# A change to a kernel

A Trainium2 kernel in Tile. Each change is traced through the code before it is run; then its result is given, and at the end why.

## The inputs

From the reference program:

~~~python
D_MODEL = 2048
BATCH = 1
SEQ = 256
DEPTH = 2
N_A_LAYERS = DEPTH // 2
N_B_LAYERS = DEPTH - N_A_LAYERS
GLA_HEADS = 4
GLA_DK = D_MODEL // 2
GLA_DV = D_MODEL
GLA_HK = GLA_DK // GLA_HEADS
GLA_HV = GLA_DV // GLA_HEADS
GATE_RANK = 16
GATE_TAU = 16.0
GLA_CHUNK = 64
GLA_IN = 2 * GLA_DK + 2 * GLA_DV + GATE_RANK
DIFF_HEADS = 8
DIFF_HD = D_MODEL // DIFF_HEADS // 2
Q_BLOCK = 128
LAMBDA_INIT_STD = 0.1
REL_BUCKETS = 32
REL_MAX_EXACT = REL_BUCKETS // 2
REL_MAX_DIST = 128
D_FF = ((8 * D_MODEL // 3 + 255) // 256) * 256
EPS = 1e-6
kernel_name = "yoco_gla_diffattn_hybrid"
_drawn_inputs = setup_inputs
def setup_inputs(seed: int = 0) -> dict:
    key = jax.random.key(seed)
    ks = jax.random.split(key, 24)
    f32 = jnp.float32
    def nrm(k, shape, scale):
        return jax.random.normal(k, shape, f32) * scale
    def gain(k, shape):
        return 1.0 + 0.05 * jax.random.normal(k, shape, f32)
    return {
        "x": nrm(ks[0], (BATCH, SEQ, D_MODEL), 1.0),
        "rel_bias_table": nrm(ks[1], (REL_BUCKETS, DIFF_HEADS), 0.5),
        "kv_norm_g": gain(ks[2], (D_MODEL,)),
        "w_kv": nrm(ks[3], (D_MODEL, 2 * D_MODEL), D_MODEL ** -0.5),
        "gla_w_in": nrm(ks[4], (N_A_LAYERS, D_MODEL, GLA_IN), D_MODEL ** -0.5),
        "gla_w_fgate": nrm(ks[5], (N_A_LAYERS, GATE_RANK, GLA_DK), GATE_RANK ** -0.5),
        "gla_b_fgate": nrm(ks[6], (N_A_LAYERS, GLA_DK), 0.1),
        "gla_norm_g": gain(ks[7], (N_A_LAYERS, GLA_HV)),
        "gla_w_out": nrm(ks[8], (N_A_LAYERS, GLA_DV, D_MODEL), GLA_DV ** -0.5),
        "diff_w_q": nrm(ks[9], (N_B_LAYERS, D_MODEL, D_MODEL), D_MODEL ** -0.5),
        "diff_lam_q1": nrm(ks[10], (N_B_LAYERS, DIFF_HD), LAMBDA_INIT_STD),
        "diff_lam_k1": nrm(ks[11], (N_B_LAYERS, DIFF_HD), LAMBDA_INIT_STD),
        "diff_lam_q2": nrm(ks[12], (N_B_LAYERS, DIFF_HD), LAMBDA_INIT_STD),
        "diff_lam_k2": nrm(ks[13], (N_B_LAYERS, DIFF_HD), LAMBDA_INIT_STD),
        "diff_subln_g": gain(ks[14], (N_B_LAYERS, 2 * DIFF_HD)),
        "diff_w_out": nrm(ks[15], (N_B_LAYERS, D_MODEL, D_MODEL), D_MODEL ** -0.5),
        "pre_mix_g": gain(ks[16], (DEPTH, D_MODEL)),
        "post_mix_g": gain(ks[17], (DEPTH, D_MODEL)),
        "pre_ffn_g": gain(ks[18], (DEPTH, D_MODEL)),
        "post_ffn_g": gain(ks[19], (DEPTH, D_MODEL)),
        "ffn_w_gate_up": nrm(ks[20], (DEPTH, D_MODEL, 2 * D_FF), D_MODEL ** -0.5),
        "ffn_w_down": nrm(ks[21], (DEPTH, D_FF, D_MODEL), D_FF ** -0.5),
    }
def setup_inputs(seed=0):
    import zlib
    import numpy as np
    out = dict(_drawn_inputs(seed))
    spreads = {}
    factors = {}
    for name, (base, spread) in spreads.items():
        noise = np.random.default_rng([zlib.crc32(name.encode()), seed]).standard_normal(out[name].shape)
        drawn = base * np.exp(spread * noise) if base else spread * noise
        out[name] = __import__('jax').numpy.asarray(drawn.astype(out[name].dtype))
    for name, factor in factors.items():
        out[name] = (out[name] * factor).astype(out[name].dtype)
    return out
~~~

## The kernel

This version passes the check below. Parts that the changes do not touch are left out, as marked.

~~~python
import math
from contextlib import ExitStack
import numpy as np
import concourse.bass as bass
import concourse.tile as tile
from concourse import mybir
from concourse._compat import with_exitstack
from concourse.masks import make_identity
F32 = mybir.dt.float32
F32R = mybir.dt.float32r
U8 = mybir.dt.uint8
AF = mybir.ActivationFunctionType
ALU = mybir.AluOpType
AX = mybir.AxisListType
P = 128
D = 2048
SEQ = 256
KT = D // P
C = 512
D_FF = 5632
GLA_HEADS = 4
GLA_DK = 1024
GATE_RANK = 16
GATE_TAU = 16.0
CHUNK = 64
DIFF_HEADS = 8
DIFF_HD = 128
REL_BUCKETS = 32
REL_MAX_EXACT = 16
REL_MAX_DIST = 128
# ... lines 31 to 51 stand in the diff
    block("gla_w_lr", 0)
    for h in range(GLA_HEADS):
        for name in ("gla_w_k", "gla_w_q"):
            block(name, 2 * h)
            block(name, 2 * h + 1)
    for h in range(GLA_HEADS):
        chunk("gla_w_v", h)
        if h + 1 < GLA_HEADS:
            chunk("gla_w_r", h + 1)
    for c in range(4):
        chunk("gla_w_out", c)
    ffn(0)
    for c in range(4):
        chunk("w_v", c)
    for name in ("w_k", "diff_w_q"):
        for n in range(KT):
            block(name, n)
    for c in range(4):
# ... lines 70 to 75 stand in the diff
    def part(self, kt, n, sl, which):
        tile, k = self.tiles[kt // 8], kt % 8
        return tile[:, k : k + n, which, sl]
    def hi(self, kt, sl=slice(None)):
# ... lines 80 to 87 stand in the diff
        def pool(name, **kw):
            return ctx.enter_context(tc.tile_pool(name=name, bufs=1, **kw))
        self.const = pool("const")
        self.big = pool("big")
        self.ring = pool("ring")
# ... lines 93 to 101 stand in the diff
        self.pool_lo = set()
        self.cap = 2
        self.ident = self.const.tile([P, P], F32, tag="ident", name="ident")
# ... lines 105 to 114 stand in the diff
        return self.const.tile([P, w], F32, tag=f"stat{w}", name=self.uid("st"), bufs=8)
    def keep(self, name, w=1):
        return self.const.tile([P, w], F32, tag=name, name=name)
    def whole(self, i, shape, name, dt=F32):
        return self.big.tile(shape, dt, tag=f"big{i}", name=name)
    def pair(self, i, what):
        return Split([self.whole(2 * i + j, [P, KT // 2, 2, SEQ], f"{what}_{j}", F32R) for j in range(2)])
    def urgent(self, fn):
        def run(*a):
            with self.tc.high_priority():
                fn(*a)
        return run
    def defer(self, ticks, fn):
        self.later.append([ticks, fn])
    def tick(self):
        for e in self.later:
            e[0] -= 1
        due = [e for e in self.later if e[0] <= 0]
        self.later = [e for e in self.later if e[0] > 0]
# ... lines 134 to 166 stand in the diff
    def free(self):
        self.n_free += 1
        self.cap += self.n_free >= 8
        self.pump()
    def mm_act(self, ps, aT, b, s, wp, ns):
        nc = self.nc
        whi, wlo = wp
        for j in range(2):
            kt = 2 * s + j
            ah = aT.hi(kt, slice(b * P, (b + 1) * P))
            al = aT.lo(kt, slice(b * P, (b + 1) * P))
            rh = whi[:, j * C : (j + 1) * C]
            rl = wlo[:, j * C : (j + 1) * C]
            nc.tensor.matmul(ps, ah, rh, start=(kt == 0), stop=False)
            nc.tensor.matmul(ps, ah, rl, start=False, stop=False)
            nc.tensor.matmul(ps, al, rh, start=False, stop=(kt == 2 * ns - 1))
    def chunk_act(self, aT, w, n, ns, evac, s0=0, head=0, tail=0, hook=None):
        ps = [self.acc(), self.acc()]
        subs = {}
        for s in range(head):
            subs[s] = self.take(w, (n, s0 + s))
            self.mm_act(ps[0], aT, 0, s, subs[s], ns)
            self.tick()
        for s in range(head):
            self.mm_act(ps[1], aT, 1, s, subs[s], ns)
            self.free()
            self.tick()
        for s in range(head, ns - tail):
            wp = self.take(w, (n, s0 + s))
            for b in range(2):
                self.mm_act(ps[b], aT, b, s, wp, ns)
                if s == ns - 1:
                    evac(b, ps[b])
                if hook:
                    hook(s, b)
                if b:
                    self.free()
                self.tick()
        if not tail:
            return
        for s in range(ns - tail, ns):
            subs[s] = self.take(w, (n, s0 + s))
            self.mm_act(ps[0], aT, 0, s, subs[s], ns)
            self.tick()
        evac(0, ps[0])
        for s in range(ns - tail, ns):
            self.mm_act(ps[1], aT, 1, s, subs[s], ns)
# ... lines 214 to 219 stand in the diff
        for s in range(2):
            whi, wlo = self.take(w, (n, s))
            for k in range(8):
                kt = 8 * s + k
                lh = whi[:, k * P : (k + 1) * P]
                ll = wlo[:, k * P : (k + 1) * P]
                nc.tensor.matmul(ps, lh, aT.both(kt), start=(kt == 0), stop=False)
                nc.tensor.matmul(ps[:, SEQ:], ll, aT.hi(kt), start=False, stop=(kt == KT - 1))
                if k == 3:
                    self.tick()
            self.free()
            if s == 0:
                self.tick()
        evac(ps)
    def summed(self, out, p=P):
        def evac(ps):
            half = self.scratch()[:p, :SEQ]
            self.nc.scalar.copy(half, ps[:p, SEQ:])
            self.nc.vector.tensor_tensor(out=out, in0=ps[:p, :SEQ], in1=half, op=ALU.add)
        return evac
    def split_T(self, dst, kt0, src, b):
        nc = self.nc
        tp = self.tp()
        for j in range(4):
            nc.tensor.transpose(tp[:, j, :], src[:, j * P : (j + 1) * P], self.ident)
        hi, lo = (dst.part(kt0, 4, slice(b * P, (b + 1) * P), i) for i in range(2))
        nc.scalar.copy(hi, tp)
        nc.vector.tensor_tensor(out=lo, in0=tp, in1=hi.bitcast(F32), op=ALU.subtract)
    def rstd(self, ss, n, w, out=None):
# ... lines 249 to 251 left out
        if w > 1:
            nc.vector.tensor_reduce(out=st[:, 0:1], in_=ss[:, : w - 1], axis=AX.X, op=ALU.add)
            nc.vector.tensor_scalar(
                out=st[:, 3:4], in0=st[:, 0:1], scalar1=1.0 / n, scalar2=EPS, op0=ALU.mult, op1=ALU.add
            )
            rest = st[:, 3:4]
        nc.vector.tensor_scalar(
            out=st[:, 1:2], in0=ss[:, w - 1 : w], scalar1=1.0 / n, scalar2=rest, op0=ALU.mult, op1=ALU.add
        )
        out = st[:, 2:3] if out is None else out
        nc.gpsimd.tensor_tensor(out=out, in0=st[:, 1:2], in1=self.mhalf, op=ALU.pow)
        return out
    def square(self, src, acc):
# ... lines 265 to 271 stand in the diff
        nc = self.nc
        tp = self.tp()
        for j in range(4):
            nc.tensor.transpose(tp[:, j, :], xc[:, j * P : (j + 1) * P], self.ident)
        hi, lo = (dst.part(4 * c, 4, slice(b * P, (b + 1) * P), i) for i in range(2))
        g = [self.gcols[:, gi * KT + 4 * c + j : gi * KT + 4 * c + j + 1] for j in range(4)]
        for j in range(4):
            nc.scalar.activation(hi[:, j, :], tp[:, j, :], AF.Copy, scale=g[j])
        for j in range(4):
            nc.vector.scalar_tensor_tensor(
                out=lo[:, j, :], in0=tp[:, j, :], scalar=g[j], in1=hi[:, j, :].bitcast(F32),
                op0=ALU.mult, op1=ALU.subtract,
            )
    def x_square(self, ss, b, c):
        self.square(self.x[:, b, c * C : (c + 1) * C], ss[:, c : c + 1])
    def row_rstd(self, rs, name):
        nc = self.nc
        ps = self.tp()
        for b in range(2):
            dg = self.scratch()
            nc.vector.tensor_scalar(out=dg[:, :P], in0=self.ident, scalar1=rs[b], scalar2=None, op0=ALU.mult)
            nc.tensor.matmul(ps[:, b, :], self.ones, dg[:, :P], start=True, stop=True)
        r = self.const.tile([P, SEQ], F32, tag="row_rstd", name=name)
        nc.scalar.copy(r, ps[:, :2, :].rearrange("p b t -> p (b t)"))
        return r
    def add_norm(self, fgs, b, ss):
        nc = self.nc
        rs = self.rstd(ss, D, 4)
        def pieces():
            for c, fg in enumerate(fgs):
                xc = self.x[:, b, c * C : (c + 1) * C]
                nc.vector.scalar_tensor_tensor(out=xc, in0=fg, scalar=rs, in1=xc, op0=ALU.mult, op1=ALU.add)
                yield xc
        return pieces()
    def setup(self):
# ... lines 307 to 310 left out
        def load_x(b, c):
            sl = slice(c * C, (c + 1) * C)
            nc.sync.dma_start(self.x[:, b, sl], t["x"][b * P : (b + 1) * P, sl])
# ... lines 314 to 339 left out
    def setup_diff(self):
# ... lines 341 to 359 left out
        ps = self.acc()
# ... lines 361 to 371 left out
    def gla_decays(self, e, decs, glr, h):
# ... lines 373 to 379 left out
        t1, t2 = self.scratch(), self.scratch()
        for j in range(2):
            bias = self.bf[:, 2 * h + j : 2 * h + j + 1]
            sl = slice(j * SEQ, (j + 1) * SEQ)
# ... lines 384 to 387 left out
        nc.scalar.activation(t1, t1, AF.Exp, scale=-1.0)
# ... lines 389 to 407 left out
        for i, (src, sc) in enumerate(((t1, 1.0), (t1, -1.0), (t2, 1.0))):
# ... lines 409 to 414 left out
    def gla_k(self, e, dec, kp, ki, kc, kx):
# ... lines 416 to 430 left out
        for j in range(2):
            nc.vector.tensor_scalar(
                out=kx[:, j, :CHUNK], in0=kc[:, j, :CHUNK], scalar1=dec[:, j, 1:2], scalar2=None, op0=ALU.mult
            )
    def gla_q(self, e, dec, qp, qd, qx):
        nc = self.nc
        dec = dec.rearrange("p (j c) -> p j c", j=2)
        nc.vector.scalar_tensor_tensor(
            out=qd.rearrange("p j t -> p (j t)"), in0=qp, scalar=1.0 / 16.0, in1=e[:, 0, :],
            op0=ALU.mult, op1=ALU.mult,
        )
        nc.scalar.copy(qx[:, :, :CHUNK], qd[:, :, P : P + CHUNK])
        for j in range(2):
            nc.vector.tensor_scalar(
                out=qx[:, j, CHUNK:], in0=qd[:, j, P + CHUNK :], scalar1=dec[:, j, 2:3], scalar2=None, op0=ALU.mult
            )
    def gla_att(self, at, ki, kc, qd, kx, qx):
        nc = self.nc
        for b in range(2):
            sl = slice(b * P, (b + 1) * P)
            ap = self.acc()
            for i, kk in enumerate((ki, kc)):
                for j in range(2):
                    nc.tensor.matmul(
                        ap[:, i * P : (i + 1) * P], kk[:, j, sl], qd[:, j, sl], start=(j == 0), stop=(j == 1)
                    )
            nc.gpsimd.memset(at[:, b, :], 0.0)
            for i in range(2):
                cs = slice(i * CHUNK, (i + 1) * CHUNK)
                nc.vector.copy_predicated(
                    at[:, b, cs], self.tri[:, cs], ap[:, i * (P + CHUNK) : i * (P + CHUNK) + CHUNK]
                )
        xp = self.acc()
        for j in range(2):
            nc.tensor.matmul(xp[:, :P], kx[:, j, :], qx[:, j, :], start=(j == 0), stop=(j == 1))
# ... lines 466 to 477 stand in the diff
                nc.scalar.activation(sr[:, b, :], ps, AF.Silu, scale=rs[b])
                nc.vector.tensor_tensor(out=sr[:, b, :], in0=sr[:, b, :], in1=gn, op=ALU.mult)
            def evac(b, ps):
                self.defer(1 if h else 3, lambda: gated(b, ps))
            self.chunk_act(hT, "gla_w_r", h, 8, evac, hook=hook)
            return sr
        ss = [self.stat(), self.stat()]
        def first_x(s, b):
            c = s // 2
            if s % 2 == 0:
                if c < 3:
                    self.scaled_T(hT, b, c + 1, self.x[:, b, (c + 1) * C : (c + 2) * C], 0)
            else:
                self.x_square(ss[b], b, c)
            if s == 7 and b:
                rs.extend(self.rstd(ss[b], D, 4, self.keep(f"rs_mix0_{b}")) for b in range(2))
                nc.sync.dma_start(self.wf, t["gla_w_fgate"])
                nc.sync.dma_start(self.bf, t["gla_b_fgate"])
                nc.sync.dma_start(gn, t["gla_norm_g"].partition_broadcast(P))
        for b in range(2):
            self.scaled_T(hT, b, 0, self.x[:, b, :C], 0)
            self.tick()
        srs = [r_chunk(0, first_x)]
        self.defer(3, lambda: setattr(self, "row_r", self.row_rstd(rs, "row_rstd_mix0")))
        glr = s3[:GATE_RANK, 5, :SEQ]
        self.block_w(hT, "gla_w_lr", 0, self.summed(glr, GATE_RANK))
        nc.vector.tensor_tensor(out=glr, in0=glr, in1=self.row_r[:GATE_RANK, :], op=ALU.mult)
        exps = [s2[:, 3 * i : 3 * i + 3, :] for i in range(2)]
        def two(i, n):
            return s3[:, i, : 2 * n].rearrange("p (j t) -> p j t", j=2)
        ki, kc, qd, kx, qx = two(0, SEQ), two(1, SEQ), two(2, SEQ), two(3, P), two(4, P)
        ats = [gp.tile([P, 3, P], F32, tag=f"at{h}", name=f"at{h}") for h in range(GLA_HEADS)]
# ... lines 510 to 533 left out
        oT = []
        for h in range(GLA_HEADS):
            v = s5[:, 4:6, :]
            def evac(b, ps):
# ... lines 538 to 541 left out
            def att_v(h=h):
                os = []
                for b in range(2):
# ... lines 545 to 552 left out
                    os.append((o, ss))
                def normed():
                    for b, (o, ss) in enumerate(os):
                        nc.vector.scalar_tensor_tensor(
                            out=s5[:, 6 + b, :], in0=o, scalar=self.rstd(ss, C, 1), in1=srs[h][:, b, :],
                            op0=ALU.mult, op1=ALU.mult,
                        )
                self.defer(3, normed)
            def out_T(h=h):
                for b in range(2):
                    self.split_T(oT[0], 4 * h, s5[:, 6 + b, :], b)
            self.defer(4, att_v)
            self.defer(9, out_T)
            if h + 1 < GLA_HEADS:
                srs.append(r_chunk(h + 1))
        return oT[0]
    def proj_out(self, aT, w, post, after, name):
        nc = self.nc
        ss = [self.stat(), self.stat()]
        f = []
        for c in range(4):
            g = self.gain(post, c)
            def evac(b, ps):
                if not f:
                    f.append(self.whole(5, [P, 2, D], name))
                nc.vector.tensor_tensor(out=f[0][:, b, c * C : (c + 1) * C], in0=ps, in1=g, op=ALU.mult)
                self.square(ps, ss[b][:, c : c + 1])
# ... lines 580 to 609 stand in the diff
                    fc = f[:, b, c * C : (c + 1) * C]
                    if gidx == 0:
                        nc.scalar.copy(fc, ps)
                        return
# ... lines 614 to 626 stand in the diff
        ctx = {}
        bias = dp.tile([P, SEQ], F32, tag="bias", name=f"bias{h}", bufs=2)
        src = self.bias_dram[h]
        nc.sync.dma_start(bias, bass.AP(tensor=src.tensor, offset=src.offset + 127, ap=[[383, P], [1, SEQ]]))
        def scores():
            ctx["s"] = []
            for b in range(2):
                n = P * (b + 1)
                sp = self.acc()
# ... lines 636 to 640 left out
                s = dp.tile([P, 2, n], F32, tag=f"s{b}", name=f"s{h}_{b}")
                nc.vector.tensor_tensor(
                    out=s, in0=sp3, in1=bias[:, None, SEQ - n :].to_broadcast([P, 2, n]), op=ALU.add
# ... lines 644 to 650 left out
                ctx["s"].append((s, st))
        def combine():
            for s, st in ctx["s"]:
                nc.vector.reciprocal(st[:, 4:6], st[:, 2:4])
                nc.vector.tensor_tensor(out=st[:, 6:7], in0=st[:, 5:6], in1=self.neg_lam, op=ALU.mult)
                nc.vector.tensor_scalar(
                    out=s[:, 1, :], in0=s[:, 1, :], scalar1=st[:, 6:7], scalar2=None, op0=ALU.mult
                )
                nc.vector.scalar_tensor_tensor(
                    out=s[:, 0, :], in0=s[:, 0, :], scalar=st[:, 4:5], in1=s[:, 1, :], op0=ALU.mult, op1=ALU.add
                )
        def a_T():
            tpa = self.tp()
            for b, (s, _) in enumerate(ctx["s"]):
                for kb in range(b + 1):
                    nc.tensor.transpose(tpa[:, b + kb, :], s[:, 0, kb * P : (kb + 1) * P], self.ident)
            ctx["aT"] = dp.tile([P, 3, P], F32, tag="aT", name=f"aT{h}")
            nc.scalar.copy(ctx["aT"], tpa[:, :3, :])
        def att_v():
            ctx["o"] = []
            for b in range(2):
                o = self.acc()
                for kb in range(b + 1):
                    nc.tensor.matmul(
                        o[:, :SEQ], ctx["aT"][:, b + kb, :], v[:, kb, h * SEQ : (h + 1) * SEQ],
                        start=(kb == 0), stop=(kb == b),
                    )
                ss = self.stat()
                self.square(o[:, :SEQ], ss[:, 0:1])
                ctx["o"].append((o, ss))
# ... lines 681 to 687 stand in the diff
                ctx["og"].append(og)
        def out_T():
            tpo = self.tp()
            for b in range(2):
                for j in range(2):
                    nc.tensor.transpose(tpo[:, 2 * j + b, :], ctx["og"][b][:, j * P : (j + 1) * P], self.ident)
            hi, lo = (oT.part(2 * h, 2, slice(None), i) for i in range(2))
            tpo2 = tpo.rearrange("p (j b) t -> p j (b t)", j=2)
            nc.scalar.copy(hi, tpo2)
            nc.vector.tensor_tensor(out=lo, in0=tpo2, in1=hi.bitcast(F32), op=ALU.subtract)
        for subs, fn in ((3, scores), (6, combine), (9, a_T), (11, att_v), (13, normed), (14, out_T)):
            self.defer(subs, fn)
    def norm_to(self, dst, gi, rs, name):
        def after(b, xs):
            xc = []
            ss = self.stat()
            for c in range(4):
                self.defer(1 + c // 2, self.urgent(lambda: xc.append(next(xs))))
                self.defer(CHAIN[c], self.urgent(lambda c=c: self.scaled_T(dst, b, c, xc[c], gi)))
                self.defer(11 + c // 2, lambda c=c: self.x_square(ss, b, c))
            self.defer(13, lambda: rs.append(self.rstd(ss, D, 4, self.keep(f"{name}{b}"))))
        return after
    def run(self):
        nc, tc, t = self.nc, self.tc, self.t
        self.setup()
        self.pool_lo.update(range(1, 8, 2))
        hT = self.pair(0, "h_mix0")
        rs = []
        with tc.tile_pool(name="gla", bufs=1) as gp:
# ... lines 717 to 726 stand in the diff
            def after(b, xs):
                if b == 0:
                    hkv.append(self.pair(0, "h_kv"))
# ... lines 730 to 736 stand in the diff
            def q_norm(b, c):
                self.scaled_T(hq, b, c, self.x[:, b, c * C : (c + 1) * C], 3)
            for c in range(4):
                def evac(b, ps):
                    nc.scalar.activation(v[:, b, c * C : (c + 1) * C], ps, AF.Identity, scale=rs_kv[b])
                self.chunk_act(hkv[0], "w_v", c, 8, evac, head=SKEW if c == 0 else 0)
                if c == 0:
                    for i in range(8):
                        self.defer(16 + 5 * i, lambda i=i: q_norm(i // 4, i % 4))
            kT = self.whole(4, [P, KT, SEQ], "k_sh")
            row = self.row_rstd(rs_kv, "row_rstd_kv")
            for i in range(KT // 2):
                for j in range(2):
                    self.block_w(hkv[0], "w_k", 2 * i + j, self.summed(kT[:, 2 * i + j, :]))
                    if j == 0:
                        self.tick()
                kp = kT[:, 2 * i : 2 * i + 2, :]
                nc.vector.tensor_tensor(
                    out=kp, in0=kp, in1=row[:, None, :].to_broadcast([P, 2, SEQ]), op=ALU.mult
                )
                self.tick()
            oT = self.pair(0, "diff_oT")
            for h in range(DIFF_HEADS):
                q = dp.tile([P, 2, SEQ], F32, tag="q", name=f"q{h}", bufs=2)
                for j in range(2):
                    self.block_w(hq, "diff_w_q", 2 * h + j, self.summed(q[:, j, :]))
                    if j == 0:
                        self.tick()
                nc.vector.scalar_tensor_tensor(
                    out=q, in0=q, scalar=DIFF_HD ** -0.5,
                    in1=row[:, None, :].to_broadcast([P, 2, SEQ]), op0=ALU.mult, op1=ALU.mult,
                )
                self.diff_stages(dp, oT, q, kT, v, h)
# ... lines 770 to 789 stand in the diff
def _act(w):
    k, n = w.shape
    return w.reshape(k // 256, 2, P, n // C, C).transpose(3, 0, 2, 1, 4).reshape(n // C, k // 256, P, 1024)
def _wst(w):
    k, n = w.shape
    return w.reshape(2, 8, P, n // P, P).transpose(3, 0, 2, 1, 4).reshape(n // P, 2, P, 1024)
def _onehot():
# ... lines 797 to 804 left out
def _layout(inp):
    a = {k: np.asarray(v) for k, v in inp.items()}
    wi = a["gla_w_in"][0]
    lr = np.concatenate([wi[:, 6144:6160], np.zeros((D, P - GATE_RANK), wi.dtype)], axis=1)
    row = lambda v: v.reshape(-1, v.shape[-1])
    return {
        "x": a["x"][0],
        "gcols": np.concatenate(
            [
                v.reshape(KT, P).T
# ... lines 815 to 820 left out
        "w_k": _wst(a["w_kv"][:, :D]),
# ... lines 822 to 862 left out
~~~

## The check

Each version is built for the chip and then run in the instruction-level simulator with its race detector on. The run must end, and the outputs must be finite and agree with the reference within bounds. A version can fail by a data race, a semaphore race, a deadlock, NaN or inf, wrong values, a read of memory that it has not written, or a refusal by the build. The simulator fills memory that was never written with NaN and refuses most reads of bytes that still belong to an earlier tile. Tile gives a tile its slot at its first write; tiles of one tag take their slots in the order in which the code first writes them, while other ready work may be reordered; a deadlock over slots is found when the kernel is built.

## Change 1, to the kernel above

~~~diff
--- before.py
+++ after.py
@@ -31,21 +31,32 @@
 EPS = 1e-6
 NEG = -1.0e30
 LAMBDA_INIT = 0.8 - 0.6 * math.exp(-0.3 * 1)
-FF_GROUPS = ((0, 1, 2), (3, 4, 5, 6), (7, 8, 9, 10))
+FF_GROUPS = ((0, 1), (2, 3, 4), (5, 6, 7), (8, 9, 10))
+FAST = (0, 3, 6)
 SKEW = 7
 CHAIN = (3, 4, 5, 6)
-NRAW, NRING = 4, 9
+NRAW, NRING = 5, 9
 def weight_stream():
     out = []
     def chunk(name, n, ns=8, s0=0):
-        out.extend((name, (n, s0 + s)) for s in range(ns))
+        out.extend((name, (n, s0 + s), "plain") for s in range(ns))
     def block(name, n):
-        out.extend((name, (n, s)) for s in range(2))
+        out.extend((name, (n, s), "plain") for s in range(2))
+    def duo(name, n1, n2):
+        for s in range(8):
+            if s in FAST:
+                out.extend((name, (n1, n2, s), kind) for kind in ("a", "c", "d", "b"))
+            else:
+                out.append((name, (n1, s), "plain"))
+                out.append((name, (n2, s), "plain"))
     def ffn(i):
         for grp in FF_GROUPS:
             for c in grp:
-                chunk(f"w_gu{i}", c)
-                chunk(f"w_gu{i}", 11 + c)
+                if c == 0:
+                    chunk(f"w_gu{i}", c)
+                    chunk(f"w_gu{i}", 11 + c)
+                else:
+                    duo(f"w_gu{i}", c, 11 + c)
             for c in range(4):
                 chunk(f"w_d{i}", c, 2 * len(grp), 2 * grp[0])
     chunk("gla_w_r", 0)
@@ -70,6 +81,15 @@
         chunk("diff_w_out", c)
     ffn(1)
     return out
+def load_list(stream):
+    out = []
+    for name, idx, kind in stream:
+        if kind == "plain":
+            out.append((name, idx))
+        elif kind == "a":
+            n1, n2, s = idx
+            out.extend([(name, (n1, s)), (name, (n2, s))])
+    return out
 class Split:
     def __init__(self, tiles):
         self.tiles = tiles
@@ -80,8 +100,23 @@
         return self.part(kt, 1, sl, 0)[:, 0, :]
     def lo(self, kt, sl=slice(None)):
         return self.part(kt, 1, sl, 1)[:, 0, :]
+    def tokens(self, kt, b):
+        sl = slice(b * P, (b + 1) * P)
+        return self.hi(kt, sl), self.lo(kt, sl)
     def both(self, kt):
         return self.tiles[kt // 8][:, kt % 8, :, :].rearrange("p w t -> p (w t)")
+class Forms:
+    def __init__(self, fast, diff):
+        self.f, self.d = fast, diff
+        self.plain = [k for k in range(KT) if k // 2 not in FAST]
+    def fast(self, i, which):
+        return tuple(self.f[:, i, p, which, :] for p in range(2))
+    def diff(self, kt):
+        d, i = self.place(kt)
+        return tuple(d[:, i, p, :] for p in range(2))
+    def place(self, kt):
+        i, n = self.plain.index(kt), self.d[0].shape[1]
+        return (self.d[0], i) if i < n else (self.d[1], i - n)
 class Trunk:
     def __init__(self, ctx, tc, t):
         self.ctx, self.tc, self.nc, self.t = ctx, tc, tc.nc, t
@@ -93,9 +128,12 @@
         self.hs = pool("hs")
         self.psum = pool("psum", space=bass.MemoryType.PSUM)
         self.dram = pool("dram", space=bass.MemoryType.DRAM)
-        self.n = 0
+        self.n = self.n_acc = self.n_tp = 0
+        self.seven = False
         self.later = []
         self.stream = weight_stream()
+        self.loads = load_list(self.stream)
+        self.n_used = self.n_done = 0
         self.subs = {}
         self.raws = {}
         self.n_dma = self.n_conv = self.n_take = self.n_free = 0
@@ -105,10 +143,14 @@
     def uid(self, s):
         self.n += 1
         return f"{s}_{self.n}"
+    def bank(self, i, name, shape):
+        return self.psum.tile(shape, F32, tag=f"bank{i}", name=self.uid(name))
     def acc(self):
-        return self.psum.tile([P, C], F32, tag="acc", name=self.uid("acc"), bufs=6)
+        self.n_acc += 1
+        return self.bank(self.n_acc % 6, "acc", [P, C])
     def tp(self):
-        return self.psum.tile([P, 4, P], F32, tag="tp", name=self.uid("tp"), bufs=2)
+        self.n_tp += 1
+        return self.bank(7 if self.seven else 6 + self.n_tp % 2, "tp", [P, 4, P])
     def scratch(self):
         return self.hs.tile([P, C], F32, tag="hs", name=self.uid("hs"), bufs=3)
     def stat(self, w=4):
@@ -134,33 +176,60 @@
         for e in due:
             e[1]()
     def load(self):
-        name, idx = self.stream[self.n_dma]
+        name, idx = self.loads[self.n_dma]
         raw = self.ring.tile([P, 1024], F32, tag="raw", name=self.uid("raw"), bufs=NRAW)
         self.nc.sync.dma_start(raw, self.t[name][idx])
         self.raws[self.n_dma] = raw
         self.n_dma += 1
+    def raw(self):
+        if self.n_dma == self.n_used:
+            self.load()
+        self.n_used += 1
+        return self.raws.pop(self.n_used - 1)
+    def split(self, src, pool=False):
+        nc = self.nc
+        w = src.shape[-1]
+        tag, bufs = ("", NRING) if w == 1024 else ("5", 1)
+        hi = self.ring.tile([P, w], F32R, tag="hi" + tag, name=self.uid("hi"), bufs=bufs)
+        nc.scalar.copy(hi, src)
+        lo = self.ring.tile([P, w], F32R, tag="lo" + tag, name=self.uid("lo"), bufs=bufs)
+        eng = nc.gpsimd if pool else nc.vector
+        eng.tensor_tensor(out=lo, in0=src, in1=hi.bitcast(F32), op=ALU.subtract)
+        return hi, lo
+    def sums(self):
+        nc = self.nc
+        r1, r2 = self.pending
+        t2 = self.ring.tile([P, C], F32, tag="sum", name=self.uid("sum"), bufs=1)
+        def add(out, in0, in1):
+            nc.vector.tensor_tensor(out=out, in0=in0, in1=in1, op=ALU.add)
+        add(r1[:, :C], r1[:, :C], r2[:, :C])
+        add(r2[:, :C], r2[:, :C], r2[:, C:])
+        add(t2, r1[:, :C], r2[:, C:])
+        add(r1[:, C:], t2, r1[:, C:])
+        self.pending = r1, r2, t2
     def convert(self):
-        nc = self.nc
         n = self.n_conv
-        if self.n_dma == n:
-            self.load()
-        raw = self.raws.pop(n)
-        hi = self.ring.tile([P, 1024], F32R, tag="hi", name=self.uid("hi"), bufs=NRING)
-        nc.scalar.copy(hi, raw)
-        lo = self.ring.tile([P, 1024], F32R, tag="lo", name=self.uid("lo"), bufs=NRING)
-        eng = nc.gpsimd if n in self.pool_lo else nc.vector
-        eng.tensor_tensor(out=lo, in0=raw, in1=hi.bitcast(F32), op=ALU.subtract)
-        self.subs[n] = (hi, lo)
+        kind = self.stream[n][2]
+        self.n_done += kind in ("plain", "c", "b")
+        if kind == "plain":
+            self.subs[n] = self.split(self.raw(), n in self.pool_lo)
+        elif kind == "a":
+            self.pending = self.raw(), self.raw()
+            self.subs[n] = self.split(self.pending[0])
+        else:
+            if kind == "c":
+                self.sums()
+            self.subs[n] = self.split(self.pending["cbd".index(kind)])
         self.n_conv += 1
     def pump(self):
         n = len(self.stream)
         while self.n_conv < min(n, self.n_free + NRING, self.n_take + self.cap):
             self.convert()
-            while self.n_dma < min(n, self.n_conv + NRAW):
+            while self.n_dma < min(len(self.loads), self.n_done + NRAW):
                 self.load()
-    def take(self, name, idx):
+    def take(self, name, idx, kind="plain"):
         n = self.n_take
-        assert self.stream[n] == (name, idx), (self.stream[n], name, idx)
+        assert self.stream[n] == (name, idx, kind), (self.stream[n], name, idx, kind)
         self.n_take += 1
         self.pump()
         return self.subs.pop(n)
@@ -214,6 +283,86 @@
             self.free()
             self.tick()
         evac(1, ps[1])
+    def triple(self, ps, a, w, j, first, last):
+        nc = self.nc
+        ah, al = a
+        wh, wl = (t[:, j * C : (j + 1) * C] for t in w)
+        nc.tensor.matmul(ps, ah, wh, start=first, stop=False)
+        nc.tensor.matmul(ps, ah, wl, start=False, stop=False)
+        nc.tensor.matmul(ps, al, wh, start=False, stop=last)
+    def duo_act(self, aT, forms, w, n1, n2, early, late):
+        self.seven = True
+        ps = [self.bank(i, "acc", [P, C]) for i in range(7)]
+        for s in range(8):
+            k1, k2 = 2 * s, 2 * s + 1
+            if s in FAST:
+                f = FAST.index(s)
+                plan = {
+                    "a": ((0, (k1, 0)), (1, (k2, 0))),
+                    "c": ((4, (f, 0)), (3, (k2, 1))),
+                    "d": ((5, (f, 1)),),
+                    "b": ((6, (f, 2)), (2, (f, 3))),
+                }
+                first, last = s == FAST[0], s == FAST[-1]
+                for kind, prods in plan.items():
+                    wp = self.take(w, (n1, n2, s), kind)
+                    for j, (bank, (i, which)) in enumerate(prods):
+                        plain = kind == "a" or bank == 3
+                        a = aT.tokens(i, which) if plain else forms.fast(i, which)
+                        stop = last and bank in (0, 5, 6)
+                        self.triple(ps[bank], a, wp, j, first, stop)
+                    self.free()
+                    if kind != "d":
+                        self.tick()
+                if last:
+                    early(ps)
+                continue
+            for n, pair in ((n1, ((1, 0), (3, 1))), (n2, ((4, 1), (2, 2)))):
+                wp = self.take(w, (n, s))
+                for bank, which in pair:
+                    for j in range(2):
+                        a = forms.diff(k1 + j) if which == 2 else aT.tokens(k1 + j, which)
+                        self.triple(ps[bank], a, wp, j, False, s == 7 and j == 1)
+                    if s == 7:
+                        late(bank, ps)
+                    if bank in (2, 3):
+                        self.free()
+                    self.tick()
+        self.seven = False
+    def build_forms(self, aT, fast, diff, temp):
+        nc = self.nc
+        forms = Forms(fast, diff)
+        def op(out, in0, in1, how):
+            nc.vector.tensor_tensor(out=out, in0=in0, in1=in1, op=how)
+        def split(dst, src):
+            hi, lo = dst
+            nc.scalar.copy(hi, src)
+            op(lo, src, hi.bitcast(F32), ALU.subtract)
+        def fast_step(i):
+            k1 = 2 * FAST[i]
+            hi, lo = (aT.part(k1, 2, slice(None), p).bitcast(F32) for p in range(2))
+            r = temp[:, :C].rearrange("p (k t) -> p k t", k=2)
+            v = temp[:, C : 2 * C].rearrange("p (w t) -> p w t", w=4)
+            op(r, hi, lo, ALU.add)
+            a11, a21, a12, a22 = (r[:, k, b * P : (b + 1) * P] for k in range(2) for b in range(2))
+            op(v[:, 2, :], a11, a21, ALU.subtract)
+            op(v[:, 0, :], a21, a22, ALU.subtract)
+            op(v[:, 1, :], v[:, 2, :], a22, ALU.add)
+            op(v[:, 3, :], a12, v[:, 1, :], ALU.subtract)
+            split(tuple(fast[:, i, p, :, :] for p in range(2)), v)
+        def diff_step(k, n):
+            d, at = forms.place(k)
+            u, v = (temp[:, (2 + p) * C : (2 + p) * C + n * P].rearrange("p (k t) -> p k t", k=n) for p in range(2))
+            for out, p in ((u, 0), (v, 1)):
+                a, b = (aT.part(k, n, slice(h * P, (h + 1) * P), p).bitcast(F32) for h in range(2))
+                op(out, a, b, ALU.subtract)
+            op(u, u, v, ALU.add)
+            split(tuple(d[:, at : at + n, p, :] for p in range(2)), u)
+        steps = [lambda i=i: fast_step(i) for i in range(len(FAST))]
+        for s in range(8):
+            if s not in FAST:
+                steps.append(lambda s=s: diff_step(2 * s, 2))
+        return forms, steps
     def block_w(self, aT, w, n, evac):
         nc = self.nc
         ps = self.acc()
@@ -265,7 +414,7 @@
         junk = self.hs.tile([P, C], F32, tag="junk", name=self.uid("junk"), bufs=1)
         self.nc.scalar.activation(junk[:, : src.shape[-1]], src, AF.Square, accum_out=acc)
     def gain(self, vec, c):
-        g = self.hs.tile([P, C], F32, tag="gain", name=self.uid("gain"), bufs=3)
+        g = self.hs.tile([P, C], F32, tag="gain", name=self.uid("gain"), bufs=2)
         self.nc.sync.dma_start(g, vec[:, c * C : (c + 1) * C].partition_broadcast(P))
         return g
     def scaled_T(self, dst, b, c, xc, gi):
@@ -466,12 +615,12 @@
         nc.scalar.copy(at[:, 2, :], xp[:, :P])
     def gla(self, gp, hT, rs):
         nc, t = self.nc, self.t
-        self.wf = gp.tile([GATE_RANK, GLA_DK], F32, tag="wf", name="wf")
         self.bf = gp.tile([P, 8], F32, tag="bf", name="bf")
         gn = gp.tile([P, C], F32, tag="gnorm", name="gnorm")
         s5 = self.whole(5, [P, 8, C], "gla_vr")
         s2 = self.whole(2, [P, 8, C], "gla_exps")
         s3 = self.whole(3, [P, 8, C], "gla_qk")
+        self.wf = s2[:GATE_RANK, 6:8, :].rearrange("p a b -> p (a b)")
         def r_chunk(h, hook=None):
             sr = s5[:, 2 * (h % 2) : 2 * (h % 2) + 2, :]
             def gated(b, ps):
@@ -580,30 +729,80 @@
                 if c == 3:
                     after(b, self.add_norm([f[0][:, b, i * C : (i + 1) * C] for i in range(4)], b, ss[b]))
             self.chunk_act(aT, w, c, 8, self.urgent(evac) if c == 3 else evac, tail=SKEW if c == 3 else 0)
-    def ffn(self, fp, hT, rs, gi, wgu, wd, post, after, name, side=None):
-        nc = self.nc
-        f = self.whole(5, [P, 2, D], name)
+    def gated_duo(self, hT, forms, w, c, rs, new_sg):
+        nc = self.nc
+        made = []
+        def op(out, in0, in1, how):
+            nc.vector.tensor_tensor(out=out, in0=in0, in1=in1, op=how)
+        def gated(b, up):
+            sg = made[0]
+            nc.vector.scalar_tensor_tensor(
+                out=sg[:, b, :], in0=up, scalar=rs[b], in1=sg[:, b, :], op0=ALU.mult, op1=ALU.mult
+            )
+        def early(ps):
+            made.extend((new_sg(), self.scratch(), self.scratch()))
+            sg, v, x = made
+            nc.scalar.copy(sg[:, 0, :], ps[0])
+            op(v, ps[5], sg[:, 0, :], ALU.subtract)
+            op(x, ps[6], v, ALU.subtract)
+        def late(bank, ps):
+            sg, v, x = made
+            if bank == 1:
+                op(sg[:, 0, :], ps[1], sg[:, 0, :], ALU.add)
+                nc.scalar.activation(sg[:, 0, :], sg[:, 0, :], AF.Silu, scale=rs[0])
+            elif bank == 3:
+                op(sg[:, 1, :], ps[3], x, ALU.add)
+                nc.scalar.activation(sg[:, 1, :], sg[:, 1, :], AF.Silu, scale=rs[1])
+            elif bank == 4:
+                op(x, ps[4], x, ALU.subtract)
+                op(v, ps[4], v, ALU.add)
+                gated(1, x)
+            else:
+                op(v, ps[2], v, ALU.add)
+                gated(0, v)
+        self.duo_act(hT, forms, w, c, 11 + c, early, late)
+        return made[0]
+    def ffn(self, fp, hT, rs, gi, wgu, wd, post, after, name, reload, side=None):
+        nc = self.nc
+        temp = self.whole(5, [P, 2 * D], f"{name}_temp")
+        both = self.whole(4, [P, KT, 2, P], f"{name}_forms", F32R)
+        cut = 4 * len(FAST)
+        fast = both[:, :cut, :, :].rearrange("p (f w) h t -> p f h w t", w=4)
+        more = fp.tile([P, 2 * len(FAST), 2, P], F32R, tag="diff", name=f"{name}_diff")
+        diff = both[:, cut:, :, :], more
+        forms, steps = self.build_forms(hT, fast, diff, temp)
         ss = [self.stat(), self.stat()]
         for gidx, grp in enumerate(FF_GROUPS):
             gT = self.pair(gi, f"{name}_gT{gidx}")
             for i, c in enumerate(grp):
-                sg = fp.tile([P, 2, C], F32, tag="sg", name=self.uid("sg"), bufs=2)
+                def new_sg():
+                    return fp.tile([P, 2, C], F32, tag="sg", name=self.uid("sg"))
+                if c:
+                    sg = self.gated_duo(hT, forms, wgu, c, rs, new_sg)
+                    self.defer(4, lambda sg=sg, gT=gT, i=i: [self.split_T(gT, 4 * i, sg[:, b, :], b) for b in range(2)])
+                    continue
+                sg = new_sg()
                 def evac_gate(b, ps):
                     nc.scalar.activation(sg[:, b, :], ps, AF.Silu, scale=rs[b])
                 def evac_up(b, ps):
                     nc.vector.scalar_tensor_tensor(
                         out=sg[:, b, :], in0=ps, scalar=rs[b], in1=sg[:, b, :], op0=ALU.mult, op1=ALU.mult
                     )
-                first = gidx == 0 and i == 0
-                if side and gidx == 1 and i == 0:
-                    self.defer(8, side)
-                self.chunk_act(hT, wgu, c, 8, evac_gate, head=SKEW if first else 0)
+                self.chunk_act(hT, wgu, c, 8, evac_gate, head=SKEW)
+                for j, step in enumerate(steps):
+                    self.defer(2 * j + 1, step)
                 self.chunk_act(hT, wgu, 11 + c, 8, evac_up)
                 def gate_T(sg=sg, gT=gT, i=i):
                     for b in range(2):
                         self.split_T(gT, 4 * i, sg[:, b, :], b)
                 self.defer(3, gate_T)
             last = gidx == len(FF_GROUPS) - 1
+            if gidx == 0:
+                f = self.whole(5, [P, 2, D], name)
+                if side:
+                    self.defer(20, side)
+            if last:
+                reload()
             for c in range(4):
                 g = self.gain(post, c) if last else None
                 def evac(b, ps):
@@ -614,13 +813,15 @@
                     nc.vector.tensor_tensor(out=fc, in0=ps, in1=fc, op=ALU.add)
                     if last:
                         self.square(fc, ss[b][:, c : c + 1])
-                        fg = fp.tile([P, C], F32, tag="fg", name=self.uid("fg"), bufs=2) if c == 3 else fc
+                        fg = self.scratch() if c == 3 else fc
                         nc.vector.tensor_tensor(out=fg, in0=fc, in1=g, op=ALU.mult)
                         if c == 3:
                             fgs = [f[:, b, i * C : (i + 1) * C] for i in range(3)] + [fg]
                             after(b, self.add_norm(fgs, b, ss[b]))
+                skewed = last and c == 3
                 self.chunk_act(
-                    gT, wd, c, 2 * len(grp), self.urgent(evac) if last and c == 3 else evac, s0=2 * grp[0], tail=SKEW if last and c == 3 else 0
+                    gT, wd, c, 2 * len(grp), self.urgent(evac) if skewed else evac, s0=2 * grp[0],
+                    tail=2 * len(grp) if skewed else 0,
                 )
     def diff_stages(self, dp, oT, q, kT, v, h):
         nc = self.nc
@@ -681,7 +882,7 @@
         def normed():
             ctx["og"] = []
             for b, (o, ss) in enumerate(ctx["o"]):
-                og = dp.tile([P, SEQ], F32, tag=f"og{b}", name=f"og{h}_{b}")
+                og = ctx["s"][1][0][:, b, :]
                 nc.vector.scalar_tensor_tensor(
                     out=og, in0=o[:, :SEQ], scalar=self.rstd(ss, SEQ, 1), in1=self.subg, op0=ALU.mult, op1=ALU.mult
                 )
@@ -717,10 +918,16 @@
             oT = self.gla(gp, hT, rs)
             hT = self.pair(0, "h_ffn0")
             rs = []
-            self.proj_out(
-                oT, "gla_w_out", t["post_mix_g"][0:1],
-                self.norm_to(hT, 1, rs, "rs_ffn0_"), "f_mix0",
-            )
+            x_mix0 = self.dram.tile([2, P, D], F32, tag="x_mix0", name="x_mix0")
+            norm = self.norm_to(hT, 1, rs, "rs_ffn0_")
+            def stored(b, xs, norm=norm):
+                norm(b, xs)
+                self.defer(4, lambda: nc.sync.dma_start(x_mix0[b], self.x[:, b, :]))
+            self.proj_out(oT, "gla_w_out", t["post_mix_g"][0:1], stored, "f_mix0")
+        def reload(src, name):
+            self.x = self.whole(4, [P, 2, D], name)
+            for b in range(2):
+                nc.sync.dma_start(self.x[:, b, :], src[b])
         x_dram = self.dram.tile([2, P, D], F32, tag="x_dram", name="x_dram")
         hkv, rs_kv = [], []
         with tc.tile_pool(name="ffn0", bufs=1) as fp:
@@ -730,7 +937,7 @@
                     self.norm_kv = self.norm_to(hkv[0], 2, rs_kv, "rs_kv_")
                 self.norm_kv(b, xs)
                 self.defer(4, lambda: nc.sync.dma_start(x_dram[b], self.x[:, b, :]))
-            self.ffn(fp, hT, rs, 1, "w_gu0", "w_d0", t["post_ffn_g"][0:1], after, "f_ffn0", self.setup_diff)
+            self.ffn(fp, hT, rs, 1, "w_gu0", "w_d0", t["post_ffn_g"][0:1], after, "f_ffn0", lambda: reload(x_mix0, "x_ffn0"), self.setup_diff)
         with tc.tile_pool(name="diff", bufs=1) as dp:
             v = self.whole(5, [P, 2, D], "v_sh")
             hq = self.pair(1, "h_q")
@@ -770,20 +977,18 @@
                 self.tick()
             hT = self.pair(1, "h_ffn1")
             rs = []
-            def load_x():
-                self.x = self.whole(4, [P, 2, D], "x_mid")
-                for b in range(2):
-                    nc.sync.dma_start(self.x[:, b, :], x_dram[b])
-            self.defer(32, load_x)
-            self.proj_out(
-                oT, "diff_w_out", t["post_mix_g"][1:2],
-                self.norm_to(hT, 4, rs, "rs_ffn1_"), "f_mix1",
-            )
+            x_mix1 = self.dram.tile([2, P, D], F32, tag="x_mix1", name="x_mix1")
+            norm = self.norm_to(hT, 4, rs, "rs_ffn1_")
+            def stored(b, xs):
+                norm(b, xs)
+                self.defer(4, lambda: nc.sync.dma_start(x_mix1[b], self.x[:, b, :]))
+            self.defer(32, lambda: reload(x_dram, "x_mid"))
+            self.proj_out(oT, "diff_w_out", t["post_mix_g"][1:2], stored, "f_mix1")
         with tc.tile_pool(name="ffn1", bufs=1) as fp:
             def store(b, xs):
                 for c, xc in enumerate(xs):
                     nc.sync.dma_start(t["out"][b * P : (b + 1) * P, c * C : (c + 1) * C], xc)
-            self.ffn(fp, hT, rs, 0, "w_gu1", "w_d1", t["post_ffn_g"][1:2], store, "f_ffn1")
+            self.ffn(fp, hT, rs, 0, "w_gu1", "w_d1", t["post_ffn_g"][1:2], store, "f_ffn1", lambda: reload(x_mix1, "x_ffn1"))
 @with_exitstack
 def yoco_trunk(ctx: ExitStack, tc: tile.TileContext, tensors):
     Trunk(ctx, tc, tensors).run()
~~~

### Trace

1. Hunks in order.
- Constants: groups (0,1),(2,3,4),(5,6,7),(8,9,10); `FAST`; `NRAW` 5; stream kinds a, c, d, b.
- `load_list`, `tokens`, `Forms`: new indexing.
- `acc`/`tp`: PSUM tags `bank0`..`bank7`, one slot each; `seven`.
- `raw`, `split`, `sums`, `convert`, `pump`: tags `hi5`, `lo5`, `sum`; in-place sums on raw tiles.
- `triple`, `duo_act`, `build_forms`: seven-bank product; forms in `big4`, `temp` in `big5`.
- `gain` bufs 3 to 2; `wf` moves into `s2[:16, 6:8]`.
- `gated_duo`, `ffn`: `sg` one slot, tag `diff`, `fg` from `scratch`, new `tail`.
- `og` aliases `s1`.
- `run`: `x_mix0`, `x_mix1` in DRAM, `reload`.

2. SBUF growth per partition. `raw` +4 KiB, `hi5`+`lo5`+`sum` +6, `gain` −2: +8 throughout. GLA drops `wf` (−4), net +4. The diff pool drops `og0`, `og1` (−2), net +6. FFN: `diff` 6·2·128·4 = +6, `sg` 8 to 4, `fg` −4, net +6. The big pool is 6×16 = 96; the ring is 20+72+6 = 98; `hs` is 6+2+4 = 12. That makes 206 KiB = 210,944 bytes before `const` and the phase pool. The FFN pool adds 10 KiB: 221,184 bytes, plus `const` (`ident` 512, `ones` 512, `row_rstd` 1,024, others left out).

3. Which limit applies? The Trainium skill, "SBUF — State Buffer", gives 224 KiB active and about 208 after the descriptor scratch. The passing version holds 96+88+14+12 = 210 KiB in its FFN phase, already above 208, so its limit is above that, at most the 224 (229,376 bytes). The new FFN phase leaves at most 8,192 bytes for `const`. Diff phase: `bias` 2 KiB, `q` 4, `s0` 1, `s1` 2, `aT` 1.5 = 10.5 KiB, total 221,696 bytes, leaving at most 7,680. The rest of `const` is in left-out lines, so the sum cannot be closed. The risk is real.

4. Algebra, fast step. W1 = [B11|B12], W2 = [B21|B22], gate and up, halves k1, k2. Kind a splits W1 unchanged. `sums`: r1a = B11+B21' where r1 = [G1|G2], r2 = [U1|U2]; so r1a = G1+U1, r2a = U1+U2, t2 = G1+U1+U2, r1b = t2+G2. `"cbd".index`: c→r1, b→r2, d→t2. Forms: f0 = a21−a22, f2 = a11−a21, f1 = f2+a22, f3 = a12−f1.
- ps0 = a11·G1; ps1 = a12·G2; ps4 = f0(G1+U1); ps3 = a22(G1+G2+U1+U2); ps5 = f1(G1+U1+U2); ps6 = f2(U1+U2); ps2 = f3·U2.
- Gate b0 = ps0+ps1, correct.
- v = ps5−ps0 = (a22−a21)G1 + f1(U1+U2). x = ps6−v = (a21−a22)G1 − a22(U1+U2).
- Gate b1 = ps3+x = a21·G1 + a22·G2, correct.
- Up b1 = ps4−x = (a21−a22)U1 + a22(U1+U2) = a21·U1 + a22·U2, correct.
- Up b0 = ps2+ps4+v = U1(f0+f1) + U2(f3+f1) = a11·U1 + a12·U2, correct.

5. Plain steps. Bank 1 gets a1·G, bank 3 a2·G, bank 4 a2·U, bank 2 (a1−a2)·U. Up b0 receives a2U+(a1−a2)U = a1U. All four sums hold. `FAST[0]` = 0 gives every bank `start=True` at s=0; banks 0, 5, 6 stop at s=6, the rest at s=7. At bank 4, `x` is read for gate b1 (bank 3) before it is overwritten.

6. Forms layout. `cut` = 12; `fast` is [3,2,4,128]; `d[0]` holds 4 entries, `more` 6; `plain` has 10 entries, pairs at 0, 2 | 0, 2, 4. No pair straddles. `temp` reaches column 3·512+256, inside 4096. Each DVE operation has at most one PSUM input.

7. Timing of forms. Eight steps are deferred 1..15 ticks; the up chunk gives 16 ticks, so all are traced before the first duo. `gate_T` of chunk 0 fires 3 ticks into the duo, with `seven` set, on `bank7`.

8. `sg` with one slot. The next `new_sg()` comes at s=6, long after the deferred `split_T` at tick 4. At a group end the defer fires after 4 ticks of the down chunk: group 0, ns=4, ticks 1–4 cover s=0,1 (kt 0..3, chunk 0); s=2 then reads kt 4, written at tick 4. For ns=6, kt 8 is read at s=4. Written before read.

9. Does `x` leave `big4` before the forms arrive? `after(0)` runs at `evac(0)`, followed by 7 tail ticks; the b=0 store fires there. `after(1)` runs last, its defers tick inside the FFN head: pieces at 1, 2, store at 4, `x_square` at 11, 12, `rstd` 13. Head 7 gives 14 ticks before b=1 evacuation. `self.x` is unchanged until `reload()`. The first forms write comes later, so no cycle. The store at tick 4 follows all four pieces.

10. `big5`: `temp` is first written after the `f_mix` pieces (tick 2); `f` is first written in the first down chunk, after the last step. `reload` at the last group writes `big4` after the last duo reads the forms. Last down: ns=6, tail 6, `range(0,0)` empty, six takes without a free, under `NRING` 9. `after(0)` gets 6 ticks. In `w_v`, head 7: b=1 defers need tick 13, and `rs_kv[0]` is read after tick 15. `rs_kv` order: b0 at 13−6 = tick 7, b1 at 13. Closed.

11. Scratch for `fg`. Two `fg` tiles live in a 3-slot tag; their read is piece 3 at tick 2. `square` uses `junk`. In FFN1 `store` reads at once. `early` takes two scratch tiles; `side` deferred 20 fires in the group-0 down chunks (32 ticks), outside a duo. Slots suffice.

12. Ring. `n_done` advances at c (+1) and b (+1): r1 is last read at c, r2 at b; loads stay within `n_done`+5. `hi5` has one slot: d of s=3 is eight entries after d of s=0 (d, b, 4 plain, a, c, d = distance 8), s=6 to next s=0 is distance 6. A convert may be traced before the previous d's matmuls if `cap` reaches 6 or more. `cap` grows with every free from the eighth, so the bound is `n_free + 9`. The next d's `scalar.copy(hi5)` is then traced before the earlier d's matmuls. It waits on PE. Do those matmuls need ScalarE work traced later? Their operands were converted earlier. From s=6 d to next s=0 d: converted when `n_free` > index−9, before s=6's kind a. `early`'s ScalarE copy comes after d's matmuls, which need nothing later. The scheduler can reorder other ready work, and same-tag order is kept. No cycle on these lines.

13. Fixed PSUM tags. `acc` rotates over six banks as before. After a duo, down accumulators wait on `late` reads, traced earlier. `setup_diff` takes one `acc` with two live. `gain` with two slots: g of chunk c+2 waits on chunk c's evacuation, which needs weights already loaded on the sync queue ahead of it. Closed.

14. `wf` sits in `s2` rows 6:8; `exps` use 0:6; its DMA is at s=7 before use. Whether left-out GLA lines use `s2[:, 6:8]` cannot be seen. `og` overwrites `s1` at 13, after `a_T` read at 9; each head spans about 8 ticks, so `scores(h+1)` at 11 precedes `normed(h)` at 13. The new `s1` write waits for `out_T(h)`, whose inputs need nothing from head h+1, and `acc` banks differ.

15. Step 14 rechecked: block_w gives 3 ticks, two blocks plus two ticks = 8. `scores(h+1)` on DVE waits; `normed(h)` is other ready work and may pass it. Possible deadlock, not certain.

16. Forecast. No certain fault is found. Riskiest: the `s1` slot wait of step 15 and the space margin of step 3, then the single-slot `hi5`. The algebra closes, and `self.n_done += kind in ("plain", "c", "b")` closes the raw ring. A pass is expected by a narrow margin.

Verdict before the run: it passes the check (chance of passing: 50 in 100).

### Result

The version deadlocked.

~~~text
DeadlockException: Deadlock detected!
Tile gain_2292_12310 (needed by I-12311, InstDMACopy from kernel.py::418) is waiting for a slot of tag 'gain' of pool 'hs' (bufs=2); all of that tag's slots are held by gain_2211_11914, gain_2263_12153.
Tile acc_2243_12066 (needed by I-12067, InstMatmult from kernel.py::875) is waiting for a slot of tag 'bank1' of pool 'psum' (bufs=1); all of that tag's slots are held by acc_2212_11916.
Tile acc_2246_12071 (needed by I-12072, InstMatmult from kernel.py::875) is waiting for a slot of tag 'bank2' of pool 'psum' (bufs=1); all of that tag's slots are held by acc_2213_11917.
Tile hi_2310_12416 (needed by I-12417, InstTensorCopy from kernel.py::194) is waiting for a slot of tag 'hi' of pool 'ring' (bufs=9); all of that tag's slots are held by hi_2201_11869, hi_2255_12122, hi_2284_12277, hi_2289_12301, hi_2295_12326, hi_2298_12344, hi_2301_12362, hi_2304_12380, hi_2307_12398.
Tile raw_2312_12420 (needed by I-12421, InstDMACopy from kernel.py::181) is waiting for a slot of tag 'raw' of pool 'ring' (bufs=5); all of that tag's slots are held by raw_2297_12330, raw_2300_12348, raw_2303_12366, raw_2306_12384, raw_2309_12402.
If the tiles on a line above must be live at the same time, raise bufs= for their tag or give some of them another tag.
  line 1064, in kernel: with _tile.TileContext(nc, schedule_with_timeline_sim=True) as tc:
~~~

## Trying a fix

The message ties `acc_2243_12066` and `acc_2246_12071`, the outputs of the last head's `att_v`, to `bank1` and `bank2`, held by `acc_2212_11916` and `acc_2213_11917`. Those are the accumulators of chunk 0 of `diff_w_out`, allocated right after `gain_2211_11914`. While that chunk runs, head 6's `att_v` and head 7's `scores` take four accumulators, so `self.n_acc % 6` comes back to 1 and 2. The chunk's s = 7 needs `oT` from head 7's `out_T`, which needs `att_v`: a cycle. The gain, ring and raw lines follow from it. The old tag with `bufs=6` gave any free slot; `self.bank(self.n_acc % 6, ...)` names a busy one, so step 13's "as before" fails. A repair must give any free bank, yet seven to a duo. One tag of eight slots, shared by `acc`, `tp` and `duo_act`, supplies both.

~~~diff
--- before.py
+++ after.py
@@ -129,6 +129,5 @@
         self.psum = pool("psum", space=bass.MemoryType.PSUM)
         self.dram = pool("dram", space=bass.MemoryType.DRAM)
-        self.n = self.n_acc = self.n_tp = 0
-        self.seven = False
+        self.n = 0
         self.later = []
         self.stream = weight_stream()
@@ -144,12 +143,10 @@
         self.n += 1
         return f"{s}_{self.n}"
-    def bank(self, i, name, shape):
-        return self.psum.tile(shape, F32, tag=f"bank{i}", name=self.uid(name))
+    def bank(self, name, shape):
+        return self.psum.tile(shape, F32, tag="bank", name=self.uid(name), bufs=8)
     def acc(self):
-        self.n_acc += 1
-        return self.bank(self.n_acc % 6, "acc", [P, C])
+        return self.bank("acc", [P, C])
     def tp(self):
-        self.n_tp += 1
-        return self.bank(7 if self.seven else 6 + self.n_tp % 2, "tp", [P, 4, P])
+        return self.bank("tp", [P, 4, P])
     def scratch(self):
         return self.hs.tile([P, C], F32, tag="hs", name=self.uid("hs"), bufs=3)
@@ -292,6 +289,5 @@
         nc.tensor.matmul(ps, al, wh, start=False, stop=last)
     def duo_act(self, aT, forms, w, n1, n2, early, late):
-        self.seven = True
-        ps = [self.bank(i, "acc", [P, C]) for i in range(7)]
+        ps = [self.acc() for _ in range(7)]
         for s in range(8):
             k1, k2 = 2 * s, 2 * s + 1
@@ -329,5 +325,4 @@
                         self.free()
                     self.tick()
-        self.seven = False
     def build_forms(self, aT, fast, diff, temp):
         nc = self.nc
~~~

Head 7's `att_v` now takes free slots beside chunk 0's two. A duo holds seven and its deferred transposes use one at a time, so the eight slots suffice; eight slots of 2 KiB fill the same PSUM. New risk: accumulators and transposes now share one order of first writes. The slot waits on `s1` and `hi5` remain, but each can be delayed without a cycle, and earlier heads and the first FFN came before this stop. Later checks of values and races are unseen. Chance of passing: 77 in 100.

The patched version passed the check.

The run confirms that any free bank for `att_v` ends the deadlock. It tests no hunk alone, and the patched version was not run on a chip. The patch cures the fault and keeps the seven-bank product. It gives up the banks reserved for transposes, so `acc` and `tp` now share one order of first writes. Letting the counter pass over banks held by an open chunk is another place to mend, so "A repair must give any free bank" above is too strong.

## Why change 1 failed

By the code and the message's `bufs=1`, a tile waits for a slot of its own tag, even while other banks are free. Before the change, `tag="acc"` with `bufs=6` protected these lines: `att_v` took any released slot while the chunk kept its pair. With the fixed banks no order satisfies the waits, so the fault lies in the program and not in the scheduler's choice.

On a chip. The build stops while the instructions are being ordered, so no program exists and nothing reaches a chip.

The trace in hindsight. Step 13 went wrong: "`acc` rotates over six banks as before." It assumed that one tag with `bufs=6` hands out slots in strict rotation. For `acc`, the step checked only the FFN down chunks and `setup_diff`, and never counted the `acc()` calls of `diff_stages` made while chunk 0 of `diff_w_out` holds its pair.

The printed code held the count: the defers `(3, scores)`, `(11, att_v)`, `(14, out_T)`, the 8 ticks per head that step 15 itself found, and the 16-tick chunk of `proj_out`. Step 14's "`acc` banks differ" holds for the `att_v(h)` and `scores(h+1)` it compares, which are four successive calls, but it too was asserted without a count. Step 10's "read after tick 15" is one too late: with head 7, `rs_kv[0]` is read after 14 ticks, which still follows tick 13, so its conclusion stands. Step 9's "14 ticks before b=1 evacuation" is one too few: 14 ticks precede the b=0 evacuation and 15 the b=1 evacuation, which leaves its conclusion as it is.

The "possible deadlock" on `s1` in step 15 was not the fault: the patched version keeps that `og` alias, the single-slot `hi5`, `gain` with `bufs=2` and the same SBUF use, and passes. Step 13 closed `gain` on an evacuation that the cycle blocks.

To carry over. When one PSUM tag with several slots is replaced by one-slot tags chosen by a counter, count for each long-lived accumulator the allocations traced before its last read, deferred ones included. If the counter wraps onto it, check whether it depends on the tile that now waits.
